# A change to a kernel

A Trainium2 kernel in raw Bass. Each change is traced through the code before it is run; then its result is given, and at the end why.

## The inputs

From the reference program:

~~~python
D_MODEL = 1024
BATCH = 1
SEQ = 512
DEPTH = 2
D_MIX = D_MODEL
D_CONV = D_MIX // 2
CONV_WIDTH = 31
CONV_PAD = CONV_WIDTH // 2
HEAD_DIM = 64
N_Q_HEADS = (D_MIX - D_CONV) // HEAD_DIM
N_KV_HEADS = 2
GQA_GROUP = N_Q_HEADS // N_KV_HEADS
D_ATTN = N_Q_HEADS * HEAD_DIM
D_KV = N_KV_HEADS * HEAD_DIM
D_IN = 2 * D_CONV + D_ATTN + 2 * D_KV
WINDOW = 128
BLOCK = 128
D_FF = 2816
EPS = 1e-6
kernel_name = "hybrid_conformer_conv_swa_alibi_macaron"
_drawn_inputs = setup_inputs
def setup_inputs(seed: int = 0) -> dict:
    key = jax.random.key(seed)
    ks = jax.random.split(key, 24)
    f32 = jnp.float32
    def nrm(k, shape, scale):
        return jax.random.normal(k, shape, f32) * scale
    def gain(k, shape):
        return 1.0 + 0.02 * jax.random.normal(k, shape, f32)
    return {
        "x": jax.random.normal(ks[0], (BATCH, SEQ, D_MODEL), f32),
        "ffn1_norm": gain(ks[1], (DEPTH, D_MODEL)),
        "ffn1_w_gate": nrm(ks[2], (DEPTH, D_MODEL, D_FF), D_MODEL ** -0.5),
        "ffn1_w_up": nrm(ks[3], (DEPTH, D_MODEL, D_FF), D_MODEL ** -0.5),
        "ffn1_w_down": nrm(ks[4], (DEPTH, D_FF, D_MODEL), D_FF ** -0.5),
        "mix_norm": gain(ks[5], (DEPTH, D_MODEL)),
        "w_in": nrm(ks[6], (DEPTH, D_MODEL, D_IN), D_MODEL ** -0.5),
        "conv_w": nrm(ks[7], (DEPTH, CONV_WIDTH, D_CONV), CONV_WIDTH ** -0.5),
        "conv_b": nrm(ks[8], (DEPTH, D_CONV), 0.01),
        "conv_ln_g": gain(ks[9], (DEPTH, D_CONV)),
        "conv_ln_b": nrm(ks[10], (DEPTH, D_CONV), 0.01),
        "attn_sink": nrm(ks[11], (DEPTH, N_Q_HEADS), 0.5),
        "out_norm_conv": gain(ks[12], (DEPTH, D_CONV)),
        "out_norm_attn": gain(ks[13], (DEPTH, D_ATTN)),
        "w_out": nrm(ks[14], (DEPTH, D_MIX, D_MODEL), D_MIX ** -0.5),
        "ffn2_norm": gain(ks[15], (DEPTH, D_MODEL)),
        "ffn2_w_gate": nrm(ks[16], (DEPTH, D_MODEL, D_FF), D_MODEL ** -0.5),
        "ffn2_w_up": nrm(ks[17], (DEPTH, D_MODEL, D_FF), D_MODEL ** -0.5),
        "ffn2_w_down": nrm(ks[18], (DEPTH, D_FF, D_MODEL), D_FF ** -0.5),
        "final_norm": gain(ks[19], (D_MODEL,)),
    }
def setup_inputs(seed=0):
    import zlib
    import numpy as np
    out = dict(_drawn_inputs(seed))
    spreads = {}
    factors = {'ffn1_norm': 4.496,
     'conv_b': 3.895,
     'conv_ln_g': 12.707,
     'conv_ln_b': 27.69,
     'out_norm_conv': 18.704,
     'out_norm_attn': 16.702,
     'ffn2_norm': 7.03,
     'final_norm': 8.002}
    for name, (base, spread) in spreads.items():
        noise = np.random.default_rng([zlib.crc32(name.encode()), seed]).standard_normal(out[name].shape)
        drawn = base * np.exp(spread * noise) if base else spread * noise
        out[name] = __import__('jax').numpy.asarray(drawn.astype(out[name].dtype))
    for name, factor in factors.items():
        out[name] = (out[name] * factor).astype(out[name].dtype)
    return out
~~~

## The kernel

This version passes the check below. Parts that the changes do not touch are left out, as marked.

~~~python
import math
from contextlib import ExitStack
import numpy as np
import concourse.bass as bass
from concourse import mybir
P = 128
D_MODEL, SEQ, DEPTH, D_FF = 1024, 512, 2, 2816
D_CONV, CONV_WIDTH, HEAD_DIM = 512, 31, 64
N_Q_HEADS, N_KV_HEADS = 8, 2
GROUP = N_Q_HEADS // N_KV_HEADS
CONV_PAD = CONV_WIDTH // 2
EPS = 1e-6
MASKED = 1e30
ND = D_MODEL // P
NF = D_FF // P
NC = D_CONV // P
NB = SEQ // P
RING = 4
LINE = 64
BANKS = 4
# ... lines 21 to 41 left out
CONV_W = 24
CONV_B = CONV_W + NC * CONV_WIDTH
LN_G, LN_B, G_CONV, G_ATTN = CONV_B + 4, CONV_B + 8, CONV_B + 12, CONV_B + 16
SINK = CONV_B + 20
N_PAR = SINK + N_Q_HEADS
# ... lines 47 to 51 left out
def keys_of(b):
    first = max(0, b - 1)
# ... lines 54 to 80 left out
            for k in range(len(ATT))]
ATT_BANK[ATT["spread", NB - 1, 0]] = 6
TURNS = list(ATT)
ATT_BEFORE = [next((TURNS[j] for j in range(k - 1, -1, -1) if ATT_BANK[j] == ATT_BANK[k]), None)
# ... lines 85 to 101 stand in the diff
        def sb(name, shape, dt=F32, stack=ctx, align=32):
            return stack.enter_context(nc.sbuf_tensor(name, shape, dt, align_bytes=align))
        def sem(name):
            return ctx.enter_context(nc.semaphore(name))
# ... lines 106 to 112 left out
        par = sb("par", [P, N_PAR])
# ... lines 114 to 122 left out
        x = sb("x", [P, ND, SEQ], align=LINE)
        xs_hi = sb("xs_hi", [P, ND, SEQ], F32R)
        xs_lo = sb("xs_lo", [P, ND, SEQ], F32R)
        stage = sb("stage", [P, RING, 8 * P])
        w_hi = sb("w_hi", [P, RING, 8 * P], F32R)
        w_lo = sb("w_lo", [P, RING, 8 * P], F32R)
        work = sb("work", [P, BANKS, SEQ])
        sq = sb("sq", [P, SEQ])
        sq_sum = sb("sq_sum", [P, SEQ])
# ... lines 132 to 142 left out
        with ExitStack() as region:
# ... lines 144 to 153 left out
            glu = sb("glu", [P, NC, SEQ + 2 * CONV_PAD], F32, region)
# ... lines 155 to 161 left out
        LN_BANK = [6, 3, 6, 2]
# ... lines 163 to 169 left out
        bank = [ctx.enter_context(nc.psum_tensor(f"bank{i}", [P, SEQ], F32)) for i in range(8)]
        side_bank = bank[7]
        conv_bank = [bank[2], bank[3]]
        landed = [sem(f"landed{i}") for i in range(RING)]
# ... lines 174 to 188 left out
        x_summed = sem("x_summed")
        x_kept = sem("x_kept")
# ... lines 191 to 198 left out
        squared = sem("squared")
        sq_added = sem("sq_added")
# ... lines 201 to 208 left out
        padded = sem("padded")
        scaled = sem("scaled")
        out_scaled = sem("out_scaled")
        x_copied = sem("x_copied")
# ... lines 213 to 218 stand in the diff
        qk_hi = sem("qk_hi")
        v_turned = sem("v_turned")
        v_made = sem("v_made")
        scored = sem("scored")
# ... lines 223 to 262 left out
        def prep_no(l, which):
            return l * 3 + which
# ... lines 265 to 277 left out
        V_SLOT = BANKS - 1
        block = ctx.enter_context(nc.Block())
        @block.sync
        def _(sp):
# ... lines 282 to 284 left out
            def ffn_loads(l, which, base):
# ... lines 286 to 289 left out
                if which == 0:
                    sp.wait_ge(x_split, prep_no(l, 0) * ND + ND)
                    sp.dma_start(par[:], params[bass.ds(l, 1)].rearrange("o p n -> p (o n)")).then_inc(par_landed, 16)
                with sp.Fori(0, ND) as m:
                    at = 0
# ... lines 295 to 318 left out
        def _(pool):
# ... lines 320 to 335 left out
            def add_square(prep, m, first=False, of=sq):
                pool.wait_ge(squared, prep * ND + m + 1)
                if not first:
                    pool.wait_ge(sq_added, prep * ND + m)
                start = zero[:, 0:1].to_broadcast([P, SEQ])
                nc.gpsimd.tensor_tensor(sq_sum[:], start if first else sq_sum[:], of[:],
                                        ALU.add).then_inc(sq_added, 1)
            def ffn_steps(l, base, next_prep, last):
                with pool.Fori(0, NF // 2) as i:
                    for j in range(4):
                        low(l, base + i * 4 + j + RING, j)
                at = base + 2 * NF
                for j in range(4):
                    low(l, at + RING + j, j)
                add_square(next_prep, 0, first=True)
                with pool.Fori(1, ND - 1) as m:
                    for j in range(4):
                        low(l, at + m * 4 + RING + j, j)
                    add_square(next_prep, m)
# ... lines 355 to 361 stand in the diff
            pool.wait_ge(first_low, 1)
            pool.sem_inc(split, 1)
            pool.wait_ge(x_split, ND)
# ... lines 365 to 372 stand in the diff
                def add_products(first, count):
                    for n in range(first, first + count):
                        c, t = divmod(n, P_TAPS)
                        if t == 0:
                            continue
                        add = n - c - 1
                        if t > 1:
                            pool.wait_ge(tap_added, l * NC * (P_TAPS - 1) + add)
                        pool.wait_ge(tap_product, l * NC * P_TAPS + n + 1)
                        nc.gpsimd.tensor_tensor(y_conv[:, c, :], y_conv[:, c, :], product[add % 3][:],
                                                ALU.add).then_inc(tap_added, 1)
                def sink_args(b):
                    pool.wait_ge(scores_taken, l * N_UNITS + (b + 1) * 2 * GROUP)
                    nc.gpsimd.tensor_tensor(sink_arg[:, 2 * b:2 * b + 2, :].rearrange("p g c -> p (g c)"),
                                            neg_max[:, 2 * b:2 * b + 2, :].rearrange("p g c -> p (g c)"),
                                            par[:, SINK:SINK + N_Q_HEADS], ALU.add).then_inc(sink_ready, 1)
                def denominators(b):
                    pool.wait_ge(sink_exped, l * NB + b + 1)
                    pool.wait_ge(exped, l * N_UNITS + (b + 1) * 2 * GROUP)
                    nc.gpsimd.tensor_tensor(den[:, 2 * b:2 * b + 2, :].rearrange("p g c -> p (g c)"),
                                            p_sum[:, 2 * b:2 * b + 2, :].rearrange("p g c -> p (g c)"),
                                            sink_exp[:, 2 * b:2 * b + 2, :].rearrange("p g c -> p (g c)"),
                                            ALU.add).then_inc(den_made, 1)
                def add_channel(c):
                    pool.wait_ge(taps_merged, l * NC + c + 1)
                    if c > 1:
                        pool.wait_ge(channels_added, l * (NC - 1) + c - 1)
                    nc.gpsimd.tensor_tensor(channel_sum[:], y_conv[:, 0, :] if c == 1 else channel_sum[:],
                                            y_conv[:, c, :], ALU.add).then_inc(channels_added, 1)
                done = 0
                for t in range(12):
                    mix_low(t)
                    add_products(done, P_SPREAD[t])
                    done += P_SPREAD[t]
                add_products(done, P_SPREAD[12])
                done += P_SPREAD[12]
                add_products(done, P_SPREAD[13])
                done += P_SPREAD[13]
                sink_args(0)
                for g in range(N_GROUPS):
# ... lines 413 to 415 left out
                        denominators(DEN_IN.index(g))
                    late = sum(u // GROUP == g for u in LATE_PRODUCTS)
                    add_products(done, late)
# ... lines 419 to 425 stand in the diff
                    if g >= 4:
                        mix_low(12 + g - 4)
                for s in range(4):
                    low(l, MIX_S + 16 + s + RING, s % RING)
                    for m in (2 * s, 2 * s + 1):
                        pool.wait_ge(evicted, turn_no(l, MIX_T + OUT_A_TURN + m) + 1 + BANKS)
                        nc.gpsimd.tensor_tensor(x[:, m, :], x[:, m, :], work[:, m % BANKS, :],
                                                ALU.add).then_inc(x_half, 1)
                for s in range(4):
                    for m in (2 * s, 2 * s + 1):
                        add_square(prep_no(l, 2), m, first=m == 0, of=x_square[m % 2])
                    low(l, MIX_S + 20 + s + RING, s % RING)
                ffn_steps(l, FFN_SLOTS + MIX_SLOTS, prep_no(l, 3), last=True)
            pool.wait_ge(x_weighted, BY_POOL)
            pool.wait_ge(factors_copied, 1)
            for m in range(BY_POOL):
                nc.gpsimd.tensor_tensor(result[:, m, :], work[:, m, :], std[:], ALU.mult).then_inc(result_p, 1)
        @block.scalar
        def _(act):
            def high(l, n, r, uses):
                act.wait_ge(landed[r], uses * 16 + 16)
                act.wait_ge(used, slot_no(l, n) + 1)
                nc.scalar.activation(w_hi[:, r, :], stage[:, r, :], ACT.Copy).then_inc(hi_made, 1)
            def uses_of(l, n, r):
                return l * (LAYER_SLOTS // RING) + n
            def root(l, name, by_token=False):
                act.wait_ge(stat_made, stat_no(l, name) + 1)
                act.wait_ge(rstd_made, root_no(l, name) + 1)
                to, source = (std_token[:], stat_bank[name][:, 0:NB]) if by_token else (std[:], stat_bank[name][:])
                count = D_CONV if name in ("attn", "var", "conv") else D_MODEL
                nc.scalar.activation(to, source, ACT.Sqrt, bias=eps[:], scale=1.0 / count).then_inc(std_made, 1)
# ... lines 457 to 464 stand in the diff
                        f = i * 2 + j
                        high(l, base + f * 2 + RING, 2 * j, uses_of(l, base // RING + 1 + i, 0))
                        act.wait_ge(evicted, turn_no(l, turns + f * 2) + 1 + BANKS)
# ... lines 468 to 480 stand in the diff
                              xT.rearrange("(k p) n -> p k n", p=P)[:, 2 * i:2 * i + 2, :]).then_inc(x_landed[i], 16)
            act.wait_ge(small_made, 1)
            nc.scalar.activation(std_token[:, 0:1], zero[:], ACT.Copy).then_inc(table_loaded, 1)
            act.wait_ge(gain_landed, 16)
            for m in range(ND):
                if m % 2 == 0:
                    act.wait_ge(x_landed[m // 2], 16)
                nc.scalar.activation(xs_hi[:, m, :], x[:, m, :], ACT.Copy,
                                     scale=gain0[:, m:m + 1]).then_inc(x_hi_made, 1)
            def square_x(m):
                to = square_bank(m) if m else sq_sum
                if m > len(SQUARE_BANKS):
                    act.wait_ge(sq_added, m - len(SQUARE_BANKS) + 1)
                nc.scalar.activation(to[:], x[:, m, :], ACT.Square).then_inc(squared, 1)
            square_x(0)
            act.wait_ge(hi_made, 1)
            high(0, 1, 1, 0)
            for m in range(1, 4):
                square_x(m)
            high(0, 2, 2, 0)
            for m in range(4, 7):
                square_x(m)
            high(0, 3, 3, 0)
# ... lines 504 to 511 stand in the diff
                def tile_ready(t):
                    act.wait_ge(evicted, turn_no(l, MIX_T + t) + 1 + BANKS)
                def scaled_ready(t):
                    act.wait_ge(scaled, scaled_no(l, t) + 1)
                def gate_tanh(t):
                    scaled_ready(t)
                    nc.scalar.activation(in_bank(t)[:], in_bank(t)[:], ACT.Tanh, scale=0.5).then_inc(tanh_made, 1)
# ... lines 519 to 526 left out
                def exp_scores(g, c):
# ... lines 528 to 531 left out
                    nc.scalar.activation(unit, unit, ACT.Exp, bias=neg_max[:, g, c:c + 1], scale=-1.0,
# ... lines 533 to 543 left out
                def products(first, count):
                    for n in range(first, first + count):
                        c, t = divmod(n, P_TAPS)
                        add = n - c - 1
                        tile_ready(2 * c + 1)
                        at = CONV_W + c * CONV_WIDTH + V_TAPS + t
                        if t and add >= 3:
                            act.wait_ge(tap_added, l * NC * (P_TAPS - 1) + add - 2)
                        to = y_conv[:, c, :] if t == 0 else product[add % 3][:]
                        nc.scalar.activation(to, glu[:, c, V_TAPS + t:V_TAPS + t + SEQ], ACT.Copy,
                                             scale=par[:, at:at + 1]).then_inc(tap_product, 1)
                def keep_turned(g, c):
                    n = keys_of(g // 2)[1]
                    act.wait_ge(turned, l * N_UNITS + g * GROUP + c + 1)
                    if g >= PT_SLOTS and c == 0:
# ... lines 559 to 565 stand in the diff
                    mix_high(t)
                    name = IN_TILES[t]
                    if name[0] == "g":
                        gate_tanh(t)
                    elif name == "k":
# ... lines 571 to 576 stand in the diff
                for c in range(3):
                    exp_scores(0, c)
                products(done, P_SPREAD[12])
                done += P_SPREAD[12]
# ... lines 581 to 583 left out
                products(done, P_SPREAD[13])
                done += P_SPREAD[13]
# ... lines 586 to 588 left out
                nc.scalar.activation(v[:], side_bank[:].rearrange("p (b d) -> p b d", d=P), ACT.Copy).then_inc(v_made, 1)
                for c in range(3):
                    exp_scores(2, c)
                def square_channels(c):
                    act.wait_ge(centred, l * NC + c + 1)
                    nc.scalar.activation(channel_squares[c], y_conv[:, c, :], ACT.Square).then_inc(y_squared, 1)
                def high_attention(c, half):
                    at = slice(half * SEQ // 2, (half + 1) * SEQ // 2)
                    nc.scalar.activation(xs_hi[:, c, at], y_attn[:, c, at], ACT.Copy,
                                         scale=par[:, G_ATTN + c:G_ATTN + c + 1]).then_inc(y_hi_made, 1)
# ... lines 599 to 623 left out
                for c in range(NC):
                    nc.scalar.activation(squares[:, c, :], y_attn[:, c, :], ACT.Square).then_inc(y_squared, 1)
                root(l, "var", by_token=True)
                def activate_channels(c):
                    to = bank[LN_BANK[c]][:]
# ... lines 629 to 631 left out
                    nc.scalar.activation(to, y_conv[:, c, :], ACT.Silu,
                                         bias=par[:, LN_B + c:LN_B + c + 1],
                                         scale=par[:, LN_G + c:LN_G + c + 1]).then_inc(ln_silu, 1)
                    act.wait_ge(ln_silu, l * NC + c + 1)
                    nc.scalar.activation(y_hi[:, c, :], to, ACT.Copy,
                                         scale=par[:, G_CONV + c:G_CONV + c + 1]).then_inc(y_hi_made, 1)
# ... lines 638 to 652 left out
                for m in range(ND):
                    act.wait_ge(x_made, l * ND + m + 1)
                    new_x = in_bank(m)[:]
                    nc.scalar.activation(x[:, m, :], new_x, ACT.Copy).then_inc(x_copied, 1)
                    nc.scalar.activation(xs_hi[:, m, :], new_x, ACT.Copy,
                                         scale=par[:, G_FFN2 + m:G_FFN2 + m + 1]).then_inc(x_hi_made, 1)
# ... lines 659 to 663 left out
                ffn_steps(l, FFN_SLOTS + MIX_SLOTS, FFN_TURNS + MIX_TURNS, "ffn2", last=True)
            summed = (DEPTH * 2 - 1) * ND
            for m in range(BY_POOL):
                act.wait_ge(x_kept, summed + m + 1)
                nc.scalar.activation(work[:, m, :], x[:, m, :], ACT.Copy,
                                     scale=par[:, G_NEXT + m:G_NEXT + m + 1]).then_inc(x_weighted, 1)
# ... lines 670 to 678 left out
        def _(dve):
# ... lines 680 to 696 left out
            def split_x(prep, m, gain, gain_at):
                dve.wait_ge(x_hi_made, prep * ND + m + 1)
# ... lines 699 to 701 left out
            def low_sum(l, name):
                dve.wait_ge(sum_high, sum_no(l, name) + 1)
                nc.vector.tensor_tensor(sum_lo[:], sq_sum[:], sum_hi[:].bitcast(F32), ALU.subtract).then_inc(sum_split, 1)
# ... lines 705 to 716 left out
            def tile_summed(l, slot):
                dve.wait_ge(used, slot_no(l, slot) + 1 + RING)
            def scale_tile(b, w, inc=1):
                nc.vector.tensor_tensor(work[:, w, :], bank[b][:], rstd[:], ALU.mult).then_inc(evicted, inc)
            def own(l, turn):
                dve.wait_ge(evicted, turn_no(l, turn) + 1 + BANKS)
            def ffn_steps(l, base, turns, h_base, prep, name, gain_at, last=False):
                low_sum(l, name)
                recip(l, name)
                with dve.Fori(0, NF // 2) as i:
                    rstd_ready(l, name)
                    for j in range(2):
# ... lines 729 to 735 left out
                        nc.vector.tensor_tensor(work[:, 2 * j + 1, :], work[:, 2 * j, :], work[:, 2 * j + 1, :],
                                                ALU.mult).then_inc(h_made, 1)
                        dve.wait_ge(h_made, h_no + 1)
                        nc.vector.tensor_scalar(chunk(h_hi, f), work[:, 2 * j + 1, :], 1.0, None,
                                                ALU.mult).then_inc(h_hi_made, 1)
# ... lines 741 to 744 left out
                for m in range(ND):
                    new_x, no = bank[m % BANKS][:], (2 * l + h_base // NF) * ND + m + 1
                    tile_summed(l, base + 2 * NF + m * 4 + 3)
                    nc.vector.scalar_tensor_tensor(new_x, new_x, 0.5, x[:, m, :], ALU.mult,
                                                   ALU.add).then_inc(x_summed, 1)
                    dve.wait_ge(x_summed, no)
                    if last and m == ND - 1:
                        dve.wait_ge(squared, prep * ND + ND)
                    nc.vector.tensor_copy(x[:, m, :], new_x).then_inc(x_kept, 1)
                    if last:
                        if m < ND - 1:
                            dve.wait_ge(x_kept, no)
                            dve.wait_ge(sq_added, prep * ND + m)
                            nc.vector.tensor_tensor(sq[:], new_x, x[:, m, :], ALU.mult).then_inc(squared, 1)
# ... lines 759 to 767 stand in the diff
                                                   ALU.subtract).then_inc(x_split, 1)
            def high_x(m, gain, gain_at):
                nc.vector.tensor_scalar(chunk(xs_hi, m), chunk(x, m), column(gain, gain_at + m), None,
                                        ALU.mult).then_inc(x_hi_made, 1)
            dve.wait_ge(landed[0], 16)
            nc.vector.tensor_scalar(w_hi[:, 0, :], stage[:, 0, :], 1.0, None, ALU.mult).then_inc(hi_made, 1)
# ... lines 774 to 779 left out
            for m in range(1, ND):
                dve.wait_ge(squared, m + 1)
                if m > 1:
                    dve.wait_ge(sq_added, m)
                nc.vector.tensor_tensor(sq_sum[:], sq_sum[:], square_bank(m)[:],
                                        ALU.add).then_inc(sq_added, 2 if m == 1 else 1)
            for l in range(DEPTH):
                ffn_steps(l, 0, 0, 0, prep_no(l, 1), "ffn1", G_MIX)
# ... lines 788 to 796 left out
                def own_tile(t):
                    own(l, turn(t))
                def scale_in_place(t):
                    in_summed(t)
                    to = in_bank(t)[:]
                    if IN_TILES[t][0] == "q":
                        c = int(IN_TILES[t][1])
                        nc.vector.scalar_tensor_tensor(to, to, q_scale[:, c:c + 1], rstd[:], ALU.mult,
                                                       ALU.mult).then_inc(scaled, 1)
                    else:
                        nc.vector.tensor_tensor(to, to, rstd[:], ALU.mult).then_inc(scaled, 1)
                def open_gate(t):
                    dve.wait_ge(tanh_made, l * NC + t // 2 + 1)
                    nc.vector.scalar_tensor_tensor(gate_scale[:], in_bank(t)[:], 1.0, rstd[:], ALU.add,
                                                   ALU.mult).then_inc(evicted, 1)
                def gated(t):
                    in_summed(t)
                    own_tile(t - 1)
                    nc.vector.scalar_tensor_tensor(glu[:, t // 2, CONV_PAD:CONV_PAD + SEQ], in_bank(t)[:], 0.5,
                                                   gate_scale[:], ALU.mult, ALU.mult).then_inc(evicted, 1)
# ... lines 817 to 825 left out
                    nc.vector.tensor_tensor(lo, in_bank(t)[:], hi.bitcast(F32), ALU.subtract).then_inc(evicted, 1)
                def taps(first, count):
                    for n in range(first, first + count):
                        c, t = V_ORDER[n]
# ... lines 830 to 847 stand in the diff
                def bias_scores(g, c, first_tap=0, n_taps=0):
                    b, kv = divmod(g, 2)
                    first, n = keys_of(b)
                    at = (first - (b - 1)) * P
# ... lines 852 to 855 left out
                    if n_taps:
                        taps(first_tap, n_taps)
                    else:
                        dve.sem_inc(scores_seen, 1)
                    nc.vector.tensor_tensor_reduce(
                        out=probs[g % PROBS][:, c, 0:n * P], in0=att_bank("scores", g, c)[:, 0:n * P],
                        in1=dist[:, at:at + n * P], scale=slope(kv, c),
                        scalar=neg_sink[:, kv * GROUP + c:kv * GROUP + c + 1], op0=ALU.add, op1=ALU.min,
# ... lines 864 to 868 left out
                def normalise(b):
                    dve.wait_ge(o_made, l * NB + b + 1)
                    dve.wait_ge(factors_kept, l * NB + b + 1)
                    nc.vector.tensor_tensor(y_attn[:, :, b * P:(b + 1) * P],
# ... lines 873 to 878 stand in the diff
                    other = slice(HEAD_DIM * (1 - kv), HEAD_DIM * (2 - kv))
                    nc.vector.memset(k_hi[other, kv, :].bitcast(F32), 0.0).then_inc(k_padded, 1)
                    nc.vector.memset(k_lo[other, kv, :].bitcast(F32), 0.0).then_inc(k_padded, 1)
                nc.vector.tensor_scalar(neg_sink[:], par[:, SINK:SINK + N_Q_HEADS], -1.0, None,
# ... lines 883 to 889 stand in the diff
                for t in range(13):
                    name = IN_TILES[t]
                    if name[0] == "a":
                        gated(t)
                        taps(done, V_SPREAD[t])
                    else:
                        scale_in_place(t)
                        taps(done, min(2, V_SPREAD[t]))
                        if name[0] == "g":
                            open_gate(t)
                        elif name == "k":
# ... lines 901 to 903 left out
                        taps(done + min(2, V_SPREAD[t]), max(0, V_SPREAD[t] - 2))
                    done += V_SPREAD[t]
                for c in range(3):
                    bias_scores(0, c)
                taps(done, V_SPREAD[13])
                done += V_SPREAD[13]
# ... lines 910 to 913 left out
                nc.vector.tensor_tensor(work[:, V_SLOT, :], in_bank(13)[:], rstd[:], ALU.mult).then_inc(evicted, 3)
# ... lines 915 to 921 left out
                def add_channel_squares(c):
# ... lines 923 to 925 left out
                    nc.vector.tensor_tensor(channel_squares[0], channel_squares[0], channel_squares[c],
                                            ALU.add).then_inc(squares_added, 1)
                def split_attention(c, half):
                    at = slice(half * SEQ // 2, (half + 1) * SEQ // 2)
                    dve.wait_ge(y_hi_made, l * 3 * NC + half * NC + c + 1)
                    nc.vector.scalar_tensor_tensor(xs_lo[:, c, at], y_attn[:, c, at],
                                                   par[:, G_ATTN + c:G_ATTN + c + 1],
                                                   xs_hi[:, c, at].bitcast(F32), ALU.mult,
                                                   ALU.subtract).then_inc(y_split, 1)
                def centre(c):
                    nc.vector.scalar_tensor_tensor(y_conv[:, c, :], stat_bank["mean"][:], -1.0 / D_CONV,
                                                   y_conv[:, c, :], ALU.mult, ALU.add).then_inc(centred, 1)
                for u, (g, c) in enumerate(UNITS):
                    if u + LEAD < N_UNITS:
                        late = LATE_TAPS[u] if u < len(LATE_TAPS) else 0
                        bias_scores(*UNITS[u + LEAD], done, late)
                        done += late
                        if V_NO[2, V_TAPS - 1] < done <= V_NO[2, V_TAPS - 1] + late:
                            merge(2)
                    elif u < len(LATE_TAPS):
                        taps(done, LATE_TAPS[u])
                        done += LATE_TAPS[u]
# ... lines 948 to 951 left out
                    if u == len(LATE_TAPS):
                        merge(3)
                        dve.wait_ge(taps_merged, l * NC + NC)
# ... lines 955 to 968 stand in the diff
                    out_summed(16, m)
                    nc.vector.tensor_tensor(work[:, m % BANKS, :], in_bank(m)[:], rstd[:],
                                            ALU.mult).then_inc(evicted, 1)
                def scale_channels(c):
                    dve.wait_ge(y_squared, l * 3 * NC + c + 1)
                    nc.vector.tensor_tensor(y_conv[:, c, :], y_conv[:, c, :], stat_bank["var"][:],
                                            ALU.mult).then_inc(ln_scaled, 1)
                def add_result_squares(n):
                    for c in range(1, NC):
# ... lines 978 to 980 left out
                        to = channel_squares[0] if n else squares[:, 0, :]
                        of = bank[LN_BANK[c]][:] if n else squares[:, c, :]
                        nc.vector.tensor_tensor(to, to, of, ALU.add).then_inc(result_added, 1)
# ... lines 984 to 1015 left out
                def split_new_x(m):
                    dve.wait_ge(x_hi_made, prep_no(l, 2) * ND + m + 1)
# ... lines 1018 to 1020 left out
                for m in range(ND):
                    out_summed(20, m)
                    nc.vector.tensor_tensor(in_bank(m)[:], in_bank(m)[:], rstd[:], ALU.mult).then_inc(out_scaled, 1)
                    dve.wait_ge(x_half, l * ND + m + 1)
                    dve.wait_ge(out_scaled, l * ND + m + 1)
                    nc.vector.tensor_tensor(in_bank(m)[:], in_bank(m)[:], x[:, m, :], ALU.add).then_inc(x_made, 1)
# ... lines 1027 to 1029 left out
                ffn_steps(l, FFN_SLOTS + MIX_SLOTS, FFN_TURNS + MIX_TURNS, NF, prep_no(l, 3), "ffn2", G_NEXT,
                          last=l == DEPTH - 1)
# ... lines 1032 to 1038 left out
        def _(pe):
# ... lines 1040 to 1044 left out
            def weights(r, i):
                at = slice(i * P, (i + 1) * P)
# ... lines 1047 to 1053 left out
            def x_statistic(l, name):
                pe.wait_ge(sum_split, sum_no(l, name) + 1)
                every = ones_r[:]
                nc.tensor.matmul(stat_bank[name][:], every, sum_hi[:], start=True, stop=False)
                nc.tensor.matmul(stat_bank[name][:], every, sum_lo[:], start=False, stop=True).then_inc(stat_made, 1)
            def sum_tokens(to, of):
                for b in range(NB):
                    last = nc.tensor.matmul(to[:, b:b + 1], of[:, b * P:(b + 1) * P], ones[:, 0:1],
                                            start=True, stop=True)
                last.then_inc(stat_made, 1)
            def spread_factors(l, name, to=None):
                pe.wait_ge(rstd_made, root_no(l, name) + 2)
                to, factors = to or stat_bank[name], rstd_token[:, int(name != "var"), :]
                for b in range(NB):
                    last = nc.tensor.matmul(to[:, b * P:(b + 1) * P], factors[:, b:b + 1].to_broadcast([P, P]),
                                            ident[:], start=True, stop=True)
                last.then_inc(spread, 1)
            def model_tile(l, n, r, turn, b, prep=None, part=(0, ND), between=None):
                first, end = part
# ... lines 1073 to 1077 left out
                for k in range(first, end):
                    if prep is not None:
                        pe.wait_ge(x_split, prep * ND + k + 1)
                    last = triple(bank[b][:], *weights(r, k - first), xs_hi[:, k, :], xs_lo[:, k, :], k == 0,
# ... lines 1082 to 1089 left out
            def first_tiles(turn):
# ... lines 1091 to 1098 left out
                def low_high(j, k):
                    last = nc.tensor.matmul(bank[j][:], weights(j, k)[1], xs_hi[:, k, :], start=False, stop=k == ND - 1)
# ... lines 1101 to 1125 left out
            def ffn_steps(l, base, turns, h_base, prep, name, next_prep):
                first = l == 0 and name == "ffn1"
# ... lines 1128 to 1135 left out
                for m in range(ND):
# ... lines 1137 to 1142 left out
                    for n, count in enumerate(DOWN):
                        take(l, base + 2 * NF + m * 4 + n)
                        pe.wait_ge(h_split, l * 2 * NF + h_base + f + count)
                        for k in range(count):
                            last = triple(bank[m % BANKS][:], *weights(n, k), h_hi[:, f, :], h_lo[:, f, :], f == 0,
# ... lines 1148 to 1152 left out
            for l in range(DEPTH):
                ffn_steps(l, 0, 0, 0, prep_no(l, 0), "ffn1", prep_no(l, 1))
                def in_tile(t, between=None):
                    model_tile(l, MIX_S + t, t % RING, MIX_T + t, IN_BANKS[t % BANKS], prep_no(l, 1) if t == 0 else None,
                               between=between)
# ... lines 1158 to 1171 left out
                def scores(g, c):
                    b, kv = divmod(g, 2)
                    first, n = keys_of(b)
                    k = ATT["scores", g, c]
                    q, keys = slice(b * P, (b + 1) * P), slice(first * P, (first + n) * P)
                    to = att_bank("scores", g, c)[:, 0:n * P]
# ... lines 1178 to 1183 left out
                def turn_weights(g, c):
# ... lines 1185 to 1188 left out
                    for i in range(n):
                        last = nc.tensor.transpose(att_bank("turned", g, c)[:, i * P:(i + 1) * P],
                                                   probs[g % PROBS][:, c, i * P:(i + 1) * P], ident[:])
                    last.then_inc(turned, 1)
                def weigh_values(b, i):
                    first, n = keys_of(b)
# ... lines 1195 to 1197 left out
                    for kv in range(N_KV_HEADS):
                        rows = slice(HEAD_DIM * kv, HEAD_DIM * (kv + 1))
                        last = nc.tensor.matmul(side_bank[rows, :], v[:, first + i, rows],
                                                pt[:, (2 * b + kv) % PT_SLOTS, i, :, :].rearrange("p c q -> p (c q)"),
                                                start=i == 0, stop=i == n - 1, tile_position=(0, HEAD_DIM * kv))
                    if i == n - 1:
                        last.then_inc(o_made, 1)
                def spread_denominators(b):
                    pe.wait_ge(r_den_made, l * NB + b + 1)
                    bank_taken(ATT["spread", b, 0])
                    for c in range(GROUP):
                        for kv in range(N_KV_HEADS):
                            rows = slice(HEAD_DIM * kv, HEAD_DIM * (kv + 1))
                            last = nc.tensor.matmul(att_bank("spread", b, 0)[rows, c * P:(c + 1) * P],
                                                    r_den[:, 2 * b + kv, c:c + 1].to_broadcast([P, HEAD_DIM]),
                                                    ident[:], start=True, stop=True, tile_position=(0, HEAD_DIM * kv))
                    last.then_inc(factors_spread, 1)
                def out_tile(first_slot, m, hi, lo, done, between):
                    s = first_slot + m // 2
                    for c in range(NC):
                        if m == 0:
                            pe.wait_ge(y_split, l * 3 * NC + done + c + 1)
                        last = triple(in_bank(m)[:], *weights(s % RING, 4 * (m % 2) + c),
                                      hi[:, c, :], lo[:, c, :], c == 0, c == NC - 1)
                        if c == NC - 1:
                            last.then_inc(used if m % 2 else half_used, 1)
                        if (m, c) in between:
                            between[m, c]()
                def attention_tiles(between):
                    take(l, MIX_S + 16)
                    for half in range(2):
                        at = slice(half * SEQ // 2, (half + 1) * SEQ // 2)
                        for m in range(2):
                            if half == 0:
                                open_bank(l, MIX_T + OUT_A_TURN + m)
                            for c in range(NC):
                                if m == 0:
                                    pe.wait_ge(y_split, l * 3 * NC + half * NC + c + 1)
                                last = triple(in_bank(m)[:, at], *weights(16 % RING, 4 * m + c),
                                              xs_hi[:, c, at], xs_lo[:, c, at], c == 0, c == NC - 1)
                            if half:
                                last.then_inc(used if m else half_used, 1)
# ... lines 1240 to 1245 left out
                def channel_tiles(between):
                    for m in range(ND):
                        if m % 2 == 0:
                            take(l, MIX_S + 20 + m // 2)
                        if m >= BANKS:
                            pe.wait_ge(x_split, prep_no(l, 2) * ND + m - BANKS + 1)
# ... lines 1252 to 1260 left out
                def attention_statistic():
                    pe.wait_ge(result_added, (l * 2 + 1) * (NC - 1))
                    sum_tokens(stat_bank["attn"], squares[:, 0, :])
                def conv_statistic():
# ... lines 1265 to 1271 stand in the diff
                half_tile(12, 1)
                pe.wait_ge(k_padded, l * 5 + 5)
                for c in range(3):
                    scores(0, c)
# ... lines 1276 to 1284 left out
                pe.wait_ge(std_made, root_no(l, "mix") + 1)
                for b in range(NB):
                    last = nc.tensor.transpose(side_bank[:, b * P:(b + 1) * P], work[:, V_SLOT, b * P:(b + 1) * P],
                                               ident[:])
                last.then_inc(v_turned, 1)
                for c in range(1, GROUP):
                    scores(2, c)
                for u, (g, c) in enumerate(UNITS):
                    turn_weights(g, c)
                    if u + LEAD < N_UNITS:
                        scores(*UNITS[u + LEAD])
                    if u == 0:
                        pe.wait_ge(v_made, l + 1)
                    if u in WEIGH_AT:
# ... lines 1299 to 1305 stand in the diff
                attention_tiles({(2, 1): lambda: spread_factors(l, "var"),
                                 (2, 2): attention_statistic, (3, 0): lambda: spread_factors(l, "attn")})
                channel_tiles({(0, 1): conv_statistic, (1, 2): lambda: spread_factors(l, "conv")})
                pe.wait_ge(x_split, prep_no(l, 2) * ND + ND - 2)
                ffn_steps(l, FFN_SLOTS + MIX_SLOTS, FFN_TURNS + MIX_TURNS, NF, prep_no(l, 2), "ffn2", prep_no(l, 3))
            for of in (sq_sum, sq):
                if of is sq_sum:
                    pe.wait_ge(sq_added, (DEPTH * 3 + 1) * ND - 1)
                else:
                    add_zeros(bank[0], ZERO_SQUARE, True)
                    pe.wait_ge(squared, (DEPTH * 3 + 1) * ND)
                for b in range(NB):
                    last = nc.tensor.matmul(side_bank[:, b:b + 1], of[:, b * P:(b + 1) * P], ones[:, 0:1],
                                            start=of is sq_sum and b == 0, stop=of is sq and b == NB - 1)
            last.then_inc(stat_made, 1)
            add_zeros(bank[0], ZERO_ROOT, True)
            spread_factors(DEPTH, "ffn1")
            spread_factors(DEPTH, "ffn1", bank[0])
# ... lines 1324 to 1349 left out
        both = np.stack([tiles_of(a[f"{ffn}_w_gate"], P), tiles_of(a[f"{ffn}_w_up"], P)], axis=2)
# ... lines 1351 to 1378 left out
~~~

## The check

Each version is built for the chip and then run in the instruction-level simulator with its race detector on. The run must end, and the outputs must be finite and agree with the reference within bounds. A version can fail by a data race, a semaphore race, a deadlock, NaN or inf, wrong values, a read of memory that it has not written, or a refusal by the build. The simulator fills memory that was never written with NaN and refuses most reads of bytes that still belong to an earlier tile. The race detector takes semaphore waits and drains, with what follows from them, as order. Queue order serves between TensorE's matmuls and transposes, except in the row-tile case below; on another engine it does not order a compute instruction's write after an earlier compute instruction's read, whatever the distance. It also counts as data races, when nothing orders them, two engines on one PSUM bank and 32-partition quadrant, reads included; two matmuls from different row tiles of one tiling mode into one bank and quadrant; and two Pool instructions in which different Q7 cores both read or both write the same 16 partitions, the cores being counted from each operand's start partition. A wait on an engine's compute instruction covers its earlier compute instructions. Most reads of SBUF or PSUM bytes last written under another tensor's name are refused, padding included.

## Change 1, to the kernel above

~~~diff
--- before.py
+++ after.py
@@ -85,17 +85,22 @@
               for k in range(len(ATT))]
 V_TAPS = 21
 P_TAPS = CONV_WIDTH - V_TAPS
-V_ORDER = ([(0, t) for t in range(8)]
-           + [tap for t in range(13) for tap in ((1, t), (0, 8 + t))]
-           + [tap for t in range(8) for tap in ((2, t), (1, 13 + t))]
-           + [tap for t in range(13) for tap in ((3, t), (2, 8 + t))]
-           + [(3, 13 + t) for t in range(8)])
+V_ADDS = V_TAPS - 1
+V_ORDER = ([(0, t) for t in range(1, 9)]
+           + [tap for t in range(1, 13) for tap in ((1, t), (0, 8 + t))]
+           + [(1, t) for t in range(13, 16)]
+           + [tap for t in range(1, 6) for tap in ((2, t), (1, 15 + t))]
+           + [(2, t) for t in range(6, 9)]
+           + [tap for t in range(1, 13) for tap in ((3, t), (2, 8 + t))]
+           + [(3, t) for t in range(13, 21)])
 V_NO = {tap: n for n, tap in enumerate(V_ORDER)}
-V_SPREAD = [0, 0, 4, 5, 6, 6, 6, 6, 5, 5, 5, 5, 3, 2]
-P_SPREAD = [0, 0, 2, 3, 3, 3, 3, 3, 3, 3, 3, 2, 2, 2]
-LATE_PRODUCTS = range(0, 24, 3)
-LATE_TAPS = [0, 1, 0, 1] + [1] * 16 + [2, 2, 2]
-assert len(V_NO) == NC * V_TAPS and sum(V_SPREAD) + 2 + sum(LATE_TAPS) == NC * V_TAPS
+MERGE_BEFORE = {(1, 13): 0, (2, 6): 1}
+FIRST_TAP_AT = {1: 0, 3: 1, 7: 2, 9: 3}
+V_SPREAD = [0, 3, 5, 6, 6, 7, 5, 6, 5, 6, 5, 6, 4, 2]
+P_SPREAD = [0, 1, 3, 3, 3, 3, 3, 3, 3, 3, 3, 2, 2, 2]
+LATE_PRODUCTS = range(0, 18, 3)
+LATE_TAPS = [0] + [0, 1] * 5 + [1] * 7
+assert len(V_NO) == NC * V_ADDS and sum(V_SPREAD) + 2 + sum(LATE_TAPS) == NC * V_ADDS
 assert sum(P_SPREAD) + len(LATE_PRODUCTS) == NC * P_TAPS
 def encoder(nc, xT, first_gain, params, w_gu, w_down, w_in, w_out, out):
     with ExitStack() as ctx:
@@ -213,6 +218,7 @@
         scores_seen = sem("scores_seen")
         tanh_made = sem("tanh_made")
         tapped = sem("tapped")
+        first_tapped = sem("first_tapped")
         tap_product = sem("tap_product")
         tap_added = sem("tap_added")
         taps_merged = sem("taps_merged")
@@ -355,7 +361,6 @@
                 if not last:
                     for j in range(4):
                         low(l, at + ND * 4 + j, j)
-                    add_square(next_prep, ND - 1)
             pool.wait_ge(small_made, 1)
             pool.wait_ge(x_landed[2], 16)
             pool.sem_inc(split, RING - 1)
@@ -365,8 +370,6 @@
             for l in range(DEPTH):
                 for j in range(0 if l else 1, RING):
                     low(l, j, j)
-                if l:
-                    add_square(prep_no(l, 0), ND - 1)
                 ffn_steps(l, 0, prep_no(l, 1), last=False)
                 def mix_low(s):
                     low(l, MIX_S + s + RING, s % RING)
@@ -419,7 +422,7 @@
                     done += late
                     if g == 1:
                         add_channel(1)
-                    elif g == 4:
+                    elif g == 3:
                         add_channel(2)
                     if g == 4:
                         sink_args(3)
@@ -457,8 +460,12 @@
             def high_sum(l, name):
                 act.wait_ge(sq_added, (sum_no(l, name) + 1) * ND)
                 nc.scalar.activation(sum_hi[:], sq_sum[:], ACT.Copy).then_inc(sum_high, 1)
+            def square_last(prep):
+                act.wait_ge(x_kept, (prep // 3 * 2 + prep % 3) * ND)
+                nc.scalar.activation(side_bank[:], x[:, ND - 1, :], ACT.Square).then_inc(squared, 1)
             def ffn_steps(l, base, turns, name, last):
-                high_sum(l, name)
+                if name == "ffn2" or l == 0:
+                    high_sum(l, name)
                 root(l, name)
                 with act.Fori(0, NF // 2) as i:
                     for j in range(2):
@@ -468,13 +475,16 @@
                         nc.scalar.activation(work[:, 2 * j, :], work[:, 2 * j, :], ACT.Silu).then_inc(silu_made, 1)
                         high(l, base + f * 2 + 1 + RING, 2 * j + 1, uses_of(l, base // RING + 1 + i, 0))
                 at = base + 2 * NF
-                def down(m):
-                    for j in range(4):
+                def down(m, first, end):
+                    for j in range(first, end):
                         high(l, at + m * 4 + RING + j, j, uses_of(l, at // RING + 1 + m, 0))
                 with act.Fori(0, ND - 1) as m:
-                    down(m)
+                    down(m, 0, RING)
                 if not last:
-                    down(ND - 1)
+                    down(ND - 1, 0, RING - 1)
+                    square_last(prep_no(l, 1))
+                    high_sum(l, "mix")
+                    down(ND - 1, RING - 1, RING)
             act.dma_start(gain0[:], first_gain).then_inc(gain_landed, 16)
             for i in range(4):
                 act.dma_start(x[:, 2 * i:2 * i + 2, :],
@@ -504,8 +514,11 @@
             square_x(7)
             for l in range(DEPTH):
                 if l:
-                    for j in range(RING):
+                    for j in range(RING - 1):
                         high(l, j, j, uses_of(l, 0, 0))
+                    square_last(prep_no(l, 0))
+                    high_sum(l, "ffn1")
+                    high(l, RING - 1, RING - 1, uses_of(l, 0, 0))
                 ffn_steps(l, 0, 0, "ffn1", last=False)
                 def mix_high(s):
                     high(l, MIX_S + s + RING, s % RING, uses_of(l, (MIX_S + s) // RING + 1, 0))
@@ -559,7 +572,14 @@
                         act.wait_ge(o_made, l * NB + (g - PT_SLOTS) // 2 + 1)
                     src = att_bank("turned", g, c)[:, 0:n * P].rearrange("p (k q) -> p k q", q=P)
                     nc.scalar.activation(pt[:, g % PT_SLOTS, 0:n, c, :], src, ACT.Copy).then_inc(pt_made, 1)
-                high_sum(l, "mix")
+                def first_tap(c):
+                    tile_ready(2 * c + 1)
+                    if c > 1:
+                        act.wait_ge(taps_merged, l * NC + c - 1)
+                    at = CONV_W + c * CONV_WIDTH
+                    nc.scalar.activation(conv_bank[c % 2][:], glu[:, c, 0:SEQ], ACT.Identity,
+                                         bias=par[:, CONV_B + c:CONV_B + c + 1],
+                                         scale=par[:, at:at + 1]).then_inc(first_tapped, 1)
                 root(l, "mix")
                 done = 0
                 for t in range(12):
@@ -571,6 +591,8 @@
                         high_k(t)
                     elif name[0] == "q":
                         high_qk(t, q_hi[:, int(name[1]), :])
+                    if t in FIRST_TAP_AT:
+                        first_tap(FIRST_TAP_AT[t])
                     products(done, P_SPREAD[t])
                     done += P_SPREAD[t]
                 high_qk(12, q_hi[:, 3, :])
@@ -759,9 +781,14 @@
                         continue
                     nc.vector.tensor_scalar(xs_hi[:, m, :], new_x, par[:, gain_at + m:gain_at + m + 1], None,
                                             ALU.mult).then_inc(x_hi_made, 1)
-                    dve.wait_ge(x_kept, no)
-                    dve.wait_ge(sq_added, prep * ND + m)
-                    nc.vector.tensor_tensor(sq[:], new_x, x[:, m, :], ALU.mult).then_inc(squared, 1)
+                    if m < ND - 1:
+                        dve.wait_ge(x_kept, no)
+                        dve.wait_ge(sq_added, prep * ND + m)
+                        nc.vector.tensor_tensor(sq[:], new_x, x[:, m, :], ALU.mult).then_inc(squared, 1)
+                    else:
+                        dve.wait_ge(sq_added, prep * ND + m)
+                        dve.wait_ge(squared, prep * ND + m + 1)
+                        nc.vector.tensor_tensor(sq_sum[:], sq_sum[:], side_bank[:], ALU.add).then_inc(sq_added, 1)
                     dve.wait_ge(x_hi_made, prep * ND + m + 1)
                     nc.vector.scalar_tensor_tensor(xs_lo[:, m, :], new_x, par[:, gain_at + m:gain_at + m + 1],
                                                    xs_hi[:, m, :].bitcast(F32), ALU.mult,
@@ -830,18 +857,15 @@
                         to = conv_bank[c % 2][:]
                         h = glu[:, c, t:t + SEQ]
                         w = par[:, CONV_W + c * CONV_WIDTH + t:CONV_W + c * CONV_WIDTH + t + 1]
-                        if t == 0:
-                            own_tile(2 * c + 1)
-                            if c > 1:
-                                merge(c - 2)
-                                dve.wait_ge(taps_merged, l * NC + c - 1)
-                            nc.vector.tensor_scalar(to, h, w, par[:, CONV_B + c:CONV_B + c + 1], ALU.mult,
-                                                    ALU.add).then_inc(tapped, 1)
+                        if (c, t) in MERGE_BEFORE:
+                            merge(MERGE_BEFORE[c, t])
+                        if t == 1:
+                            dve.wait_ge(first_tapped, l * NC + c + 1)
                         else:
-                            dve.wait_ge(tapped, l * NC * V_TAPS + V_NO[c, t - 1] + 1)
-                            nc.vector.scalar_tensor_tensor(to, h, w, to, ALU.mult, ALU.add).then_inc(tapped, 1)
+                            dve.wait_ge(tapped, l * NC * V_ADDS + V_NO[c, t - 1] + 1)
+                        nc.vector.scalar_tensor_tensor(to, h, w, to, ALU.mult, ALU.add).then_inc(tapped, 1)
                 def merge(c):
-                    dve.wait_ge(tapped, l * NC * V_TAPS + V_NO[c, V_TAPS - 1] + 1)
+                    dve.wait_ge(tapped, l * NC * V_ADDS + V_NO[c, V_TAPS - 1] + 1)
                     dve.wait_ge(tap_added, (l * NC + c + 1) * (P_TAPS - 1))
                     nc.vector.tensor_tensor(y_conv[:, c, :], y_conv[:, c, :], conv_bank[c % 2][:],
                                             ALU.add).then_inc(taps_merged, 1)
@@ -873,6 +897,7 @@
                                             side_bank[:].rearrange("p (c q) -> p c q", q=P),
                                             token_factors[:].rearrange("p (c q) -> p c q", q=P),
                                             ALU.mult).then_inc(o_evicted, 1)
+                low_sum(l, "mix")
                 nc.vector.memset(glu[:, :, 0:CONV_PAD], 0.0).then_inc(padded, 1)
                 nc.vector.memset(glu[:, :, CONV_PAD + SEQ:], 0.0).then_inc(padded, 1)
                 for kv in range(N_KV_HEADS):
@@ -883,7 +908,6 @@
                                         ALU.mult).then_inc(neg_sink_made, 1)
                 dve.wait_ge(padded, l * 2 + 2)
                 dve.wait_ge(neg_sink_made, l + 1)
-                low_sum(l, "mix")
                 recip(l, "mix")
                 rstd_ready(l, "mix")
                 done = 0
@@ -955,14 +979,14 @@
                         dve.wait_ge(channels_added, l * (NC - 1) + NC - 2)
                         nc.vector.tensor_tensor(channel_sum[:], channel_sum[:], y_conv[:, NC - 1, :],
                                                 ALU.add).then_inc(channels_added, 1)
-                    if u == 28:
+                    if u == 24:
                         dve.wait_ge(stat_made, stat_no(l, "mean") + 1)
-                    if 28 <= u < 32:
-                        centre(u - 28)
+                    if 24 <= u < 28:
+                        centre(u - 24)
                     if u == 31:
                         for i in range(NC):
                             split_attention(i, 0)
-                assert done == NC * V_TAPS, done
+                assert done == NC * V_ADDS, done
                 def out_a(m):
                     if m >= BANKS:
                         dve.wait_ge(x_half, l * ND + m - BANKS + 1)
@@ -1265,7 +1289,7 @@
                     pe.wait_ge(result_added, (l + 1) * 2 * (NC - 1))
                     sum_tokens(stat_bank["conv"], channel_squares[0])
                 in_tile(0)
-                in_tile(1, {4: lambda: x_statistic(l, "mix")})
+                in_tile(1, {0: lambda: x_statistic(l, "mix")})
                 for t in range(2, 12):
                     in_tile(t)
                 half_tile(12, 0)
@@ -1299,7 +1323,7 @@
                         weigh_values(*WEIGH_AT[u])
                     if u in SPREAD_AT:
                         spread_denominators(SPREAD_AT.index(u))
-                    if u == 28:
+                    if u == 22:
                         channel_mean()
                 for i in range(keys_of(NB - 1)[1]):
                     weigh_values(NB - 1, i)
~~~

### Trace

1. Hunks.
- Constants: `V_ORDER` loses tap 0 (80 entries, `V_ADDS` = 20); new `MERGE_BEFORE`, `FIRST_TAP_AT`, spreads.
- New semaphore `first_tapped`.
- Pool `ffn_steps` and layer head: `add_square(.., ND - 1)` removed (`sq_added`, `sq_sum`).
- Pool: `add_channel(2)` moves from g=4 to g=3.
- ACT: `square_last` writes `side_bank` (bank 7) and increments `squared`; `high_sum` moves before the last `high`.
- ACT: `first_tap` writes `conv_bank` (banks 2, 3) from `glu`, `par`.
- DVE `ffn_steps`, m=7: adds `side_bank` into `sq_sum`.
- DVE `taps`, `merge`: new counts, a wait on `first_tapped`.
- DVE: `low_sum(l, "mix")` moves above the memsets; `centre` starts at u=24.
- PE: `x_statistic` moves to k=0 of tile 1; `channel_mean` moves to u=22.

2. Counts. `V_ORDER` has 8+24+3+10+3+24+8 = 80 entries. `V_SPREAD` sums to 66, plus 2, plus `LATE_TAPS` 12, giving 80. `P_SPREAD` sums to 34, plus 6 late, giving 40. Both assertions hold.

3. `square_last`. The wait is `x_kept >= (prep // 3 * 2 + prep % 3) * ND`: prep 1 gives 8, prep 3 gives 16, prep 4 gives 24. These equal DVE's `no` at m=7.
- `squared`: for prep 1, the prologue gives 8 and DVE m=0..6 gives 15. ACT makes 16, and DVE waits for 8+7+1 = 16. ACT's increment follows `x_kept` 8, which follows DVE's seven squares.
- `sq_added`: pool reaches 15, DVE waits for 15 and makes 16, and `high_sum` waits for (1+1)·8 = 16.
- For l=0 ffn2, DVE has `last=False` and prep 3. ACT's layer-1 head supplies the square.
- For l=1 ffn2, the `last` branch is unchanged and no `square_last` is due.
- `x_hi_made` at m=7 precedes the new wait, and PE's need of `x_split` does not block ACT's three earlier `high` calls, since they wait on `used` of down slots already consumed.

4. Is bank 7 free for that write? Its earlier users include `o_made`/`normalise` and the statistics of the previous phase. `x_kept` comes after PE's whole FFN and DVE's `recip`, and `root` is earlier on ACT behind that chain. The next PE writer, `x_statistic`, waits on `sum_split`, which follows `sum_high` and `sq_added`, so it follows DVE's read. The `stat_bank` and `SQUARE_BANKS` tables are left out. DVE's add has one PSUM input, which the Trainium skill, "PSUM — Partial Sum Buffer", allows.

5. `first_tap(0)` at t=1 writes bank 2. It waits on `tile_ready(1)`, which is `evicted` from `gated(1)`.
- That covers the `glu` interior. It also covers the padding, because DVE waited on `padded` before `gated`.
- FFN used bank 2 at m=6 and bank 3 at m=7. DVE's last read is the `x_split` instruction, earlier on DVE than `gated(1)`, so the wait covers it.
- `Identity` takes pointer bias and scale and writes fp32 to PSUM, which is legal.
- `par` is ordered through the same chain that `products` uses.

6. Tap schedule on DVE. Cumulative `done` after each t: t1 3, t2 8, t3 14, t4 20, t5 27, t6 32, t7 38, t8 43, t9 49, t10 54, t11 60, t12 64.
- (0,1) is n=0, at t=1, after `gated(1)`. ACT's `first_tap(0)` follows it with no cycle.
- (1,1) is n=8, at t=3, after `gated(3)`; `first_tap(1)` is also at t=3.
- (1,13) is n=32, the start of t=7, where `merge(0)` runs. It needs `tapped` 32 (n=31 is (0,20)) and `tap_added` 9. Products of channel 0 (n 0..9) are issued by t=4 (1+3+3+3 = 10), so both are met.
- (2,1) is n=35, in t=7, waiting on `first_tapped` 3. ACT's `first_tap(2)` at t=7 waits on `taps_merged >= 1` and `tile_ready(5)`, both earlier on DVE.
- If t=7 is an "a" tile, ACT has only `mix_high(7)` before it, which needs PE's tile 7. `gated(7)` has also waited for that tile, so there is no cycle.
- (2,6) is n=45, in t=9 (43..48). With min(2, ·) the first call covers 43 and 44, and then tile 9's split runs before n=45. `merge(1)` needs `tap_added` 18; product n=19 is issued in t=8 (19 issued after t=7, 22 after t=8), so it is met.
- (3,1) is n=48, waiting on `first_tap(3)`. At t=9 ACT first does `high_qk(9)`, which needs `scale_in_place(9)` only, and then waits on `taps_merged >= 2`, satisfied at n=45. No cycle forms.

7. Bank conflicts between ACT and DVE. While ACT writes bank 2 for channel 2, DVE runs (1,13..15) on bank 3. While ACT writes bank 3 for channel 3, DVE runs (2,6..8) on bank 2. `first_tap(1)` on bank 3 overlaps only channel-0 taps on bank 2. ACT's write after DVE's merge read is ordered by `taps_merged`. Across layers, c<2 is ordered through FFN's use of the banks and step 5.

8. `merge(2)` and `merge(3)`. (2,20) is n=71. `done` is 68 entering the unit loop. The late taps fall at u=2, 4, 6, 8, so `done` becomes 72 after u=8.
- The test `71 < done <= 71 + late` holds at u=8 only; at u=9 `late` is 0 and 72 <= 71 fails.
- `merge(2)` needs `tap_added` 27, from product n=29, issued in t=10.
- `merge(3)` runs at u=18, after n=79 at u=17. It needs the last product at unit 15, group 3.

9. Pool at g=3: `add_products`, then `add_channel(2)` waits on `taps_merged` 3 from DVE u=8.
- DVE u=8 needs nothing from pool's g=3. The `bias_scores` waits are left out, and `LEAD` is not printed.
- `mix_low(12)` at g=4 follows it.
- `add_channel` reads `y_conv[:, 2]`, whose pool writes are covered through `merge`.

10. Attention banks. Banks 2 and 3 are now free earlier than before (u=18 against u=23), so any later PE use is only relaxed, provided it waits by semaphore. The table is left out.

11. `channel_mean` at PE u=22 and `centre` at DVE u=24. `centre` waits on `stat_made`. It overwrites `y_conv[:, c]`, last read by the channel sums, which the statistic follows. Does the mean's bank collide with attention work at u=22..27? `stat_bank["mean"]` and the waits of `channel_mean` are left out. Freed bank 2 or 3 would be covered by `channels_added`, which follows `merge(3)`. `centre` still precedes `split_attention` at u=31, and ACT's `square_channels` waits on `centred`.

12. Moved statistic. PE at tile 1, k=0, waits on `sum_split`. `low_sum` is now DVE's first mix instruction and waits on `sum_high`.
- ACT's `high_sum` precedes `high` for slot 3, which PE needs only at tile 3. Slots 0..2 are already made, so no cycle forms.
- `sum_hi` is rewritten after the previous statistic was rooted on ACT.
- The memsets change only in position: `low_sum` now precedes them, which adds order. The removed pool waits guarded `sq_sum`; pool's next first add waits on `squared`, which lies after a full phase.

13. Weighing. The printed lines show no deadlock, miscount or unordered access. The riskiest new access is ACT's `first_tap` write into a reused conv bank, closed by `act.wait_ge(taps_merged, l * NC + c - 1)`. The `side_bank` square comes next, closed by `x_kept` and `squared`. The unseen bank of the mean remains an open point. The forecast is a pass.

Verdict before the run: it passes the check (chance of passing: 66 in 100).

### Result

The version passed the check. It also gave the right result on a Trainium2 chip.

## Why change 1 passed

A near version failed with a data race:

~~~text
PsumBankConflict: PSUM bank conflict (core 0): Activation READ(bank3) and the earlier DVE READ(bank3) both use PSUM bank 3, partitions 0-31, and nothing orders them: the earlier instruction is DVE instruction #181 and engine Activation is only synchronized with DVE instructions through #180.
Prior Instruction I-2929 : DVE TensorCopy wait:S[x_summed]>=8 out=[dt.float32@x_set+3584:[[4096, 128], [1, 512]]] in=[dt.float32@bank3_set:[[512, 128], [1, 512]]]  update:S[x_kept]++1
[cut]
~~~

From that version to this one:

~~~diff
--- before.py
+++ after.py
@@ -462,6 +462,6 @@
                 nc.scalar.activation(sum_hi[:], sq_sum[:], ACT.Copy).then_inc(sum_high, 1)
             def square_last(prep):
-                act.wait_ge(x_summed, (prep // 3 * 2 + prep % 3) * ND)
-                nc.scalar.activation(side_bank[:], bank[(ND - 1) % BANKS][:], ACT.Square).then_inc(squared, 1)
+                act.wait_ge(x_kept, (prep // 3 * 2 + prep % 3) * ND)
+                nc.scalar.activation(side_bank[:], x[:, ND - 1, :], ACT.Square).then_inc(squared, 1)
             def ffn_steps(l, base, turns, name, last):
                 if name == "ffn2" or l == 0:
@@ -774,8 +774,4 @@
                         dve.wait_ge(squared, prep * ND + ND)
                     nc.vector.tensor_copy(x[:, m, :], new_x).then_inc(x_kept, 1)
-                    if m == ND - 1 and not last:
-                        dve.wait_ge(sq_added, prep * ND + m)
-                        dve.wait_ge(squared, prep * ND + m + 1)
-                        nc.vector.tensor_tensor(sq_sum[:], sq_sum[:], side_bank[:], ALU.add).then_inc(sq_added, 1)
                     if last:
                         if m < ND - 1:
@@ -790,4 +786,8 @@
                         dve.wait_ge(sq_added, prep * ND + m)
                         nc.vector.tensor_tensor(sq[:], new_x, x[:, m, :], ALU.mult).then_inc(squared, 1)
+                    else:
+                        dve.wait_ge(sq_added, prep * ND + m)
+                        dve.wait_ge(squared, prep * ND + m + 1)
+                        nc.vector.tensor_tensor(sq_sum[:], sq_sum[:], side_bank[:], ALU.add).then_inc(sq_added, 1)
                     dve.wait_ge(x_hi_made, prep * ND + m + 1)
                     nc.vector.scalar_tensor_tensor(xs_lo[:, m, :], new_x, par[:, gain_at + m:gain_at + m + 1],
~~~

The easiest place to break was `square_last`. At m = 7 of the down loop, `new_x` is `bank[7 % BANKS]`, bank 3. After `x_summed`, DVE reads it three more times: the `tensor_copy` to `x`, the `xs_hi` product and the `xs_lo` split.

The deciding rule comes from the Trainium skill, "PSUM — Partial Sum Buffer": two engines on one bank and quadrant at once raise a collision, read against read included. The message agrees with it.

The near version waited on `x_summed` and squared `bank[(ND - 1) % BANKS][:]`. DVE's copy waits on the same count, so nothing ordered the two reads. The message names that copy: `wait:S[x_summed]>=8`, input `bank3`, output `x_set+3584` (7 × 512), one instruction past ACT's last synchronisation with DVE.

This version keeps ACT off bank 3. It reads `x[:, ND - 1, :]` in SBUF, and `act.wait_ge(x_kept, (prep // 3 * 2 + prep % 3) * ND)` (8, 16, 24) orders that read after the copy. In this version the `xs_hi` product comes before DVE's wait on `squared`, so waiting on `x_kept` while still reading bank 3 would likely collide with the `xs_hi` read (not run). The near version had that wait, with the add, before the product.

On bank 7, `dve.wait_ge(squared, prep * ND + m + 1)` orders DVE's add after ACT's write.

The trace in hindsight. The forecast was right. Step 3 decided it, with the `x_kept` values 8, 16, 24 and the `squared` count 16. It did not remark that the SBUF source keeps ACT off bank 3, and step 13 ranked this access second.

Step 8 is false at "product n=29, issued in t=10". `P_SPREAD` totals 28 after t=10 and 30 after t=11, so n=29 is issued in t=11, still before `merge(2)` at u=8. Step 7 is false where `first_tap(1)` overlaps channel-0 taps: it waits for `gated(3)`, and DVE's next tap is n=8, (1,1), which waits for `first_tap(1)`, so no tap overlaps it. Step 6 skips `mix_high(t)`, which ACT runs before `high_qk` at t=9; it needs only PE's tile 9, so no cycle follows.

Steps 3 (`sum_no`), 4, 6 (`high_qk(9)`), 9, 10 and 11 rested on left-out lines. The pass settles, for the checker, the doubts over bank 7, the attention banks and the mean's bank.

To carry over. When an operation moves to another engine to read a freshly computed tile, check whether its source is a PSUM bank that the first engine still reads, since two readers of one bank and quadrant collide. Reading the SBUF copy needs something that orders it after the copy, such as a wait on the semaphore of the copy, not one that covers only the sum.
